# A change to a kernel

A Trainium2 kernel in Tile. Each change is traced through the code before it is run; then its result is given, and at the end why.

## The inputs

From the reference program:

~~~python
D_MODEL = 2048
BATCH = 1
SEQ = 256
DEPTH = 1
CHUNK = 64
M_WIDTH = D_MODEL // 2
R_WIDTH = D_MODEL - M_WIDTH
M_HEADS = 4
M_HEAD_DIM = M_WIDTH // M_HEADS
R_BLOCKS = 8
R_BLOCK_DIM = R_WIDTH // R_BLOCKS
CONV_WIDTH = 4
LRU_C = 8.0
N_GROUPS = 4
EXPERTS_PER_GROUP = 8
N_EXPERTS = N_GROUPS * EXPERTS_PER_GROUP
TOP_K = 2
D_EXPERT = D_MODEL // 4
MOE_BLOCK = 128
EPS = 1e-6
IN_SPLITS = [M_WIDTH, M_WIDTH, M_WIDTH, M_WIDTH, M_HEADS, M_HEADS, R_WIDTH, R_WIDTH]
IN_WIDTH = sum(IN_SPLITS)
kernel_name = 'hybrid_mlstm_rglru_hmoe_block'
_first_inputs = setup_inputs
_narrow_inputs = setup_inputs
~~~

The reference program's inputs, by name, type and shape:

~~~text
x: float32 [1, 256, 2048]
c: float32 [1, 2048]
w_ada: float32 [1, 2048, 12288]
b_ada: float32 [1, 12288]
w_in: float32 [1, 2048, 6152]
b_gates: float32 [1, 8]
conv_qk: float32 [1, 4, 2048]
mh_norm_g: float32 [1, 1024]
lru_conv_w: float32 [1, 4, 1024]
lru_conv_b: float32 [1, 1024]
w_lru_a: float32 [1, 8, 128, 128]
b_lru_a: float32 [1, 1024]
w_lru_x: float32 [1, 8, 128, 128]
b_lru_x: float32 [1, 1024]
lru_lambda: float32 [1, 1024]
lru_norm_g: float32 [1, 1024]
w_out: float32 [1, 2048, 2048]
w_group: float32 [1, 2048, 4]
b_group: float32 [1, 4]
w_router: float32 [1, 2048, 32]
b_router: float32 [1, 32]
w_e_gate: float32 [1, 32, 2048, 512]
w_e_up: float32 [1, 32, 2048, 512]
w_e_down: float32 [1, 32, 512, 2048]
final_g: float32 [2048]
~~~

## The kernel

This version passes the check below.

~~~python
from collections import deque
import numpy as np
import concourse.bass as bass
import concourse.tile as tile
from concourse import mybir
from concourse.bass import ds
from concourse._compat import with_exitstack
F32 = mybir.dt.float32
F32R = mybir.dt.float32r
I32 = mybir.dt.int32
AF = mybir.ActivationFunctionType
OP = mybir.AluOpType
AX = mybir.AxisListType
D = 2048
S = 256
NE = 32
FE = 512
EPS = 1e-6
ROUNDS = [[(30, 2), (31, 2)]]
ROUNDS += [[(0, 3), (15, 1)], [(7, 2), (14, 2)], [(1, 3), (16, 1)], [(2, 3), (17, 1)], [(8, 2), (13, 2)],
           [(3, 3), (18, 1)], [(4, 3), (19, 1)], [(9, 2), (12, 2)], [(5, 3), (20, 1)], [(10, 2), (11, 2)],
           [(22, 1), (23, 1), (24, 1), (25, 1)], [(6, 3), (21, 1)]]
LAST = [26, 27, 28, 29]
OVER = [30, 31, 0, 1, 2, 3, 4]
NR = len(ROUNDS)
NB = 1 + 2 * len(OVER)
OVER_AFTER = 2
F1 = 3
MIDS = (5640,)
EARLY = (2,)
THR = 53
ORDER = [(n + i, kk) for n in (0, 2) for kk in range(4) for i in range(2)]
ON_DVE = {2: (), 4: (1, 3), 3: (1, 3), 5: ()}
PREFETCH = 4
C_ID, C_SEL, C_LT, C_ONE, C_MASK, C_IOTA, C_SLOT = 0, 128, 176, 304, 432, 688, 817
C_E32 = C_SLOT + NR
C_KEY = C_E32 + 32
C_P = C_KEY + 64
C_TAB = C_P + 1
C_R8 = C_TAB + 384
C_RB = C_R8 + 8
C_KC = C_RB + NR
C_B0 = C_KC + 2
NCONST = C_B0 + 2
def constants():
    c = np.zeros((128, NCONST), np.float32)
    p = np.arange(128)
    c[:, C_ID:C_ID + 128] = np.eye(128)
    c[:, C_LT:C_LT + 128] = p[:, None] < p[None, :]
    c[:, C_ONE:C_ONE + 128] = 1.0
    for m in range(8):
        c[m::32, C_SEL + m] = 1.0
    c[:, C_SEL + 11] = 1.0
    c[:, C_MASK:C_MASK + 256] = np.where(np.arange(256)[None, :] >= p[:, None], 0.0, -1e30)
    c[:, C_IOTA:C_IOTA + 129] = np.arange(129)[None, :]
    c[:, C_SLOT:C_SLOT + NR] = p[:, None] + 128 * np.arange(NR)[None, :]
    e = np.arange(32)
    c[:, C_E32:C_E32 + 32] = e
    mul = np.where(e < 2, 0.0, 32.0)
    add = np.where(e < 2, -1.0 - e, 31.0 - e)
    c[:, C_KEY:C_KEY + 32] = mul
    c[:, C_KEY + 32:C_KEY + 64] = add
    c[:32, C_KC] = mul
    c[:32, C_KC + 1] = add
    c[:, C_P] = p
    base, cap, osh = np.zeros(32), np.zeros(32), np.zeros(32)
    for r, members in enumerate(ROUNDS):
        col = 0
        for rank, tiles in members:
            base[rank], cap[rank] = 128 * r + 32 * col, 32 * tiles
            col += tiles
        assert col == 4
    for i, rank in enumerate(LAST):
        base[rank], cap[rank] = 128 * NR + 32 * i, 32
    for i, rank in enumerate(OVER):
        osh[rank] = 128 * NR + 128 + 256 * i - cap[rank] - base[rank]
    for i, t in enumerate((base, cap, osh)):
        c[:32, C_TAB + 128 * i:C_TAB + 128 * i + 128] = t[:, None]
    c[:, C_B0:C_B0 + 2] = 1 + base[30:32]
    c[:, C_R8:C_R8 + 8] = 8 - np.arange(8)
    c[:, C_RB:C_RB + NR] = 128 * np.arange(NR)
    return c
@with_exitstack
def block_kernel(ctx, tc, x, c, w_ada, b_ada, w_in, b_gates, vec_a, vec_b, w_lru_a, w_lru_x, w_out,
                 w_rt, b_rt, w_e_gate, w_e_up, w_e_down, const, out):
    nc = tc.nc
    V, A, G, PE, SP = nc.vector, nc.scalar, nc.gpsimd, nc.tensor, nc.sync
    sb = ctx.enter_context(tc.tile_pool(name="sb", bufs=1))
    psum = ctx.enter_context(tc.tile_pool(name="psum", bufs=1, space=bass.MemoryType.PSUM))
    ctx.enter_context(tc.manual_schedule(engines={mybir.EngineType.SP, mybir.EngineType.PE}))
    def pa(shape=(128, 512), name="pa"):
        return psum.tile(list(shape), F32, name=name, tag="a", bufs=6)
    def pb(shape=(128, 512), name="pb"):
        return psum.tile(list(shape), F32, name=name, tag="b", bufs=2)
    def w2(shape, name, dt=F32):
        return sb.tile(list(shape), dt, name=name, tag="w2", bufs=8)
    def st(shape, name, tag=None, bufs=1, dt=F32):
        return sb.tile(list(shape), dt, name=name, tag=tag or name, bufs=bufs)
    def small(shape, name):
        return st([128] + shape, name)
    def tcopy(o, i):
        V.tensor_copy(o, i)
    side = deque()
    sums = deque()
    def step():
        for q in (sums, side):
            if q:
                g = q.popleft()
                if next(g, "end") != "end":
                    q.append(g)
    def drain():
        while side or sums:
            step()
    ring = deque(st([128, 4, 512], f"ring{i}") for i in range(8))
    def chunk(src, cond=None):
        t = ring[0]
        ring.rotate(-1)
        if cond is None:
            SP.dma_start(t, src)
        else:
            SP.dma_start(t, src, cond=cond)
        return t
    cs = st([128, NCONST], "cs")
    c_sb = st([128, 16], "c_sb")
    X = st([128, 2, D], "X", "S1")
    SP.dma_start(c_sb, c.rearrange("(p k) -> p k", k=16))
    ident = cs[:, C_ID:C_ID + 128]
    ones = cs[:, C_ONE:C_ONE + 128]
    va = w2([128, 128], "va")
    vb = w2([32, 128], "vb")
    bg = st([128, 8], "bg")
    brt = st([128, 36], "brt")
    wg = st([128, 16, 8], "wg")
    wlru = st([128, 2, 8, 128], "wlru", "V8")
    wr = st([128, 16, 36], "wr")
    arow = {}
    def ada_start(sec):
        b = st([128, 512], "brow", bufs=2)
        V.memset(b, 0.0)
        A.dma_start(b[0:4, :], b_ada[sec * D:sec * D + D].rearrange("(a n) -> a n", a=4))
        arow[sec] = b
    A.dma_start(cs[:, :C_LT], const[:, :C_LT])
    ada_start(1)
    ada_start(0)
    A.dma_start(va, vec_a)
    A.dma_start(vb, vec_b)
    A.dma_start(bg, b_gates.to_broadcast([128, 8]))
    A.dma_start(brt, b_rt.to_broadcast([128, 36]))
    epsc = st([128, 2], "epsc")
    V.memset(epsc[:, 0:1], EPS)
    V.memset(epsc[:, 1:2], 1e-30)
    eps = epsc[:, 0:1]
    th = st([128, 16], "th16")
    A.activation(th, c_sb, AF.Tanh, scale=0.5)
    V.scalar_tensor_tensor(th, th, 1.0, c_sb, op0=OP.add, op1=OP.mult)
    cz = st([128, 16, 36], "cz")
    V.memset(cz, 0.0)
    V.tensor_scalar(cz[:, :, 3], th, 0.5, None, op0=OP.mult)
    oz = cs[:, C_SEL + 8:C_SEL + 44]
    ada = st([128, 6, 16], "ada")
    adx = st([128, 2, 16], "adx")
    def ada_w(sec, n, kk):
        col = sec * D + n * 512
        return chunk(w_ada[:, col:col + 512].rearrange("(p k) n -> p k n", k=16)[:, kk * 4:kk * 4 + 4])
    def ada_now(sec, n, ps):
        for kk in range(4):
            w = ada_w(sec, n, kk)
            for j in range(4):
                PE.matmul(ps[32 * j:32 * j + 32], cz[:, kk * 4 + j, 3 - n:35 - n], w[:, j], start=kk == 0, stop=kk == 3)
            yield
    def ada_quarters(sec, n, ps):
        row = w2([128, 512], "row")
        V.tensor_tensor(row, ps, arow[sec], op=OP.add)
        yield
        pc = pb([128, 4])
        for j in range(4):
            js = slice(j * 128, j * 128 + 128)
            PE.matmul(pc[:, j:j + 1], row[:, js], cs[:, C_SEL + n:C_SEL + n + 1], start=True, stop=True)
        one = 1.0 if sec == 1 else 0.0
        V.tensor_scalar(ada[:, sec, n * 4:n * 4 + 4], pc, one, None, op0=OP.add)
    def ada_sum(sec, n, acc, ps):
        yield
        if acc is not None:
            PE.matmul(ps[0:32], oz[:, 3 - n:35 - n], acc, start=False, stop=True, skip_group_check=True)
        if n < 3:
            return
        row = w2([128, 512], "row")
        V.tensor_tensor(row, ps, arow[sec], op=OP.add)
        yield
        one = 1.0 if sec in (1, 4) else 0.0
        for o, perm in ((ada[:, sec], False),) + (((adx[:, sec - 3], True),) if sec in (3, 4) else ()):
            pc = pb([128, 4, 4])
            for j in range(4):
                PE.matmul(pc[:, :, j], row[:, j::4] if perm else row[:, j * 128:j * 128 + 128],
                          cs[:, C_SEL:C_SEL + 4], start=True, stop=True)
            V.tensor_scalar(o, pc.rearrange("p a b -> p (a b)"), one, None, op0=OP.add)
            yield
    def ada_later():
        for sec in (2, 4, 3, 5):
            ada_start(sec)
            ps = pa()
            accs = {}
            for n, kk in ORDER:
                if kk == 0 and n in ON_DVE[sec]:
                    accs[n] = st([128, 512], "acc", bufs=2)
                acc = accs.get(n)
                w = ada_w(sec, n, kk)
                for j in range(4):
                    k = kk * 4 + j
                    if acc is None:
                        PE.matmul(ps[32 * j:32 * j + 32], cz[:, k, 3 - n:35 - n], w[:, j], start=k < 4 and n == 0,
                                  stop=n == 2 and kk == 3 and 3 in ON_DVE[sec] or n == 3 and kk == 3)
                    elif k == 0:
                        V.tensor_scalar(acc, w[:, j], cz[:, k, 3:4], None, op0=OP.mult)
                    else:
                        V.scalar_tensor_tensor(acc, w[:, j], cz[:, k, 3:4], acc, op0=OP.mult, op1=OP.add)
                if kk == 3 and (acc is not None or n == 3):
                    sums.append(ada_sum(sec, n, acc, ps))
                yield
    later = ada_later()
    def bcast(cols, pool=pb):
        p = pool([128, 4, 128])
        for j in range(4):
            PE.transpose(p[:, j], cols[:, j:j + 1].to_broadcast([128, 128]), ident)
        return p.rearrange("p a b -> p (a b)")
    def rstd_of(ss, n, name):
        r = st(list(ss.shape), name)
        A.activation(r, ss, AF.Sqrt, scale=1.0 / n, bias=eps[:ss.shape[0]])
        V.reciprocal(r, r)
        return r
    ss1 = st([128, 2], "ss1")
    xT = st([128, 16, S], "xT", "S2")
    def load_x():
        for h in range(2):
            SP.dma_start(X[:, h], x[h * 128:(h + 1) * 128])
        for h in range(2):
            A.activation(xT[:, 8 * h:8 * h + 8].rearrange("p a b -> p (a b)"), X[:, h], AF.Square,
                         accum_out=ss1[:, h:h + 1])
        r1 = rstd_of(ss1, D, "r1")
        for h in range(2):
            V.tensor_scalar(X[:, h], X[:, h], r1[:, h:h + 1], None, op0=OP.mult)
    def x_transposed(k0):
        for k in range(k0, k0 + 4, 2):
            p = pb([128, 2, S])
            for i in range(2):
                for h in range(2):
                    PE.transpose(p[:, i, h * 128:h * 128 + 128], X[:, h, (k + i) * 128:(k + i + 1) * 128], ident)
            for i in range(2):
                A.activation(xT[:, k + i], p[:, i], AF.Copy, scale=ada[:, 1, k + i:k + i + 1])
    HH = st([128, 16, S], "HH", "S3", dt=F32R)
    HL = st([128, 16, S], "HL", "S4", dt=F32R)
    def modulate(n):
        for k in range(4 * n, 4 * n + 4):
            A.activation(HH[:, k], xT[:, k], AF.Identity, bias=ada[:, 0, k:k + 1])
            V.scalar_tensor_tensor(HL[:, k], xT[:, k], ada[:, 0, k:k + 1], HH[:, k], op0=OP.add, op1=OP.subtract)
    col = st([128, 160], "col")
    hb = st([128, 3, 8], "hb")
    ls4 = st([128, 2, 8], "ls4")
    msel = st([4, 4, 128], "msel")
    cw_qk = lambda tap, ch: col[:, tap * 16 + ch:tap * 16 + ch + 1]
    cw_r = lambda tap, ch: col[:, 64 + tap * 8 + ch:64 + tap * 8 + ch + 1]
    cb_r = lambda ch: col[:, 96 + ch:97 + ch]
    lng = lambda ch: col[:, 128 + ch:129 + ch]
    def log_sigmoid(o, z, name):
        sh = list(z.shape)
        m, e, w, q = (st(sh, f"{name}{i}") for i in range(4))
        V.tensor_scalar(m, z, -1.0, None, op0=OP.mult)
        V.tensor_tensor(m, z, m, op=OP.min)
        A.activation(e, m, AF.Exp)
        V.tensor_scalar(w, e, 1.0, None, op0=OP.add)
        V.tensor_scalar(q, w, -1.0, None, op0=OP.add)
        V.tensor_tensor(q, e, q, op=OP.subtract)
        V.reciprocal(e, w)
        V.tensor_tensor(q, q, e, op=OP.mult)
        A.activation(w, w, AF.Ln)
        V.tensor_tensor(q, w, q, op=OP.add)
        V.tensor_scalar(m, z, 0.0, None, op0=OP.min)
        V.tensor_tensor(o, m, q, op=OP.subtract)
    def vectors():
        p = pb([128, 160])
        PE.transpose(p[:, :128], va, ident)
        PE.transpose(p[:, 128:160], vb, ident[:32, :32])
        tcopy(col, p)
        V.tensor_scalar(hb[:, 0:2], col[:, 104:120], 0.5, None, op0=OP.mult)
        V.tensor_scalar(hb[:, 2], col[:, 136:144], 0.5, None, op0=OP.mult)
    def decay():
        log_sigmoid(ls4[:, 0], col[:, 120:128], "lsl")
        V.tensor_scalar(ls4[:, 0], ls4[:, 0], 4.0, None, op0=OP.mult)
        V.tensor_scalar(ls4[:, 1], ls4[:, 0], -1.0, None, op0=OP.mult)
        V.tensor_scalar(msel, ident[:4, :4, None].to_broadcast([4, 4, 128]), -1.0, None, op0=OP.mult)
    mx = st([4, S], "mx")
    gcols = st([128, 2, 2, 4], "gcols")
    def gates():
        wz = w2([128, 16, 32], "wz")
        V.memset(wz, 0.0)
        tcopy(wz[:, :, 0:8], wg)
        yield
        z = st([128, 2, 8], "gz")
        p = pb([128, S])
        for k in range(16):
            o = p[32 * (k % 4):32 * (k % 4) + 32]
            PE.matmul(o, wz[:, k], HH[:, k].bitcast(F32), start=k < 4, stop=False)
            PE.matmul(o, wz[:, k], HL[:, k].bitcast(F32), start=False, stop=k >= 12)
        zr = w2([128, S], "zr")
        tcopy(zr, p)
        yield
        p = pb([128, 2, 8])
        for h in range(2):
            PE.matmul(p[:, h], zr[:, h * 128:h * 128 + 128], cs[:, C_SEL:C_SEL + 8], start=True, stop=True)
        V.tensor_tensor(z, p, bg[:, None].to_broadcast([128, 2, 8]), op=OP.add)
        lf = st([128, 2, 4], "lf")
        log_sigmoid(lf, z[:, :, 4:8], "lsf")
        yield
        gl, fa, om = (w2([4, 2, S], n) for n in ("gl", "fa", "om"))
        for i, t in enumerate((z[:, :, 0:4], lf)):
            p = pb([4, S])
            for h in range(2):
                PE.transpose(p[:, h * 128:h * 128 + 128], t[:, h], ident)
            tcopy(gl[:, i], p)
        V.memset(om[:, 0], 1.0)
        V.tensor_tensor_scan(fa[:, 0], om[:, 0], gl[:, 1], 0.0, op0=OP.mult, op1=OP.add)
        V.tensor_tensor(fa[:, 1], gl[:, 0], fa[:, 0], op=OP.subtract)
        V.tensor_tensor_scan(mx, om[:, 0], fa[:, 1], 0.0, op0=OP.mult, op1=OP.max)
        V.tensor_tensor(om[:, 1], fa[:, 0], mx, op=OP.add)
        A.activation(om[:, 1], om[:, 1], AF.Exp, scale=-1.0)
        yield
        p = pb([128, 2, 2, 4])
        for i, q in enumerate((fa, om)):
            for h in range(2):
                PE.transpose(p[:, i, h], q[:, 1, h * 128:h * 128 + 128], ident[:4, :4])
        tcopy(gcols, p)
    def split(s):
        ws = st([128, 2, 512], "ws", bufs=5, dt=F32R)
        A.activation(ws[:, 0], s, AF.Copy)
        V.tensor_tensor(ws[:, 1], s, ws[:, 0], op=OP.subtract)
        return ws[:, 0], ws[:, 1]
    def by_channel(ps, kk, col0, mid=None):
        w = chunk(w_in[kk * 512:kk * 512 + 512, col0:col0 + 512].rearrange("(k p) n -> p k n", p=128))
        for j in range(4):
            if mid and j == 1:
                mid()
            wh, wl = split(w[:, j])
            k = kk * 4 + j
            for ch in range(4):
                o = ps[ch // 2][:, ch % 2]
                cc = slice(ch * 128, ch * 128 + 128)
                PE.matmul(o, wh[:, cc], HH[:, k], start=k == 0 and ch % 2 == 0, stop=False, skip_group_check=True)
                PE.matmul(o, wh[:, cc], HL[:, k], start=False, stop=False, skip_group_check=True)
                PE.matmul(o, wl[:, cc], HH[:, k], start=False, stop=k == 15, skip_group_check=True)
    def by_token(ps, w, AH, AL, ka, first, last, mid=None):
        for j in range(4):
            if mid and j == 2:
                mid()
            wh, wl = split(w[:, j])
            for h in range(2):
                t = slice(h * 128, h * 128 + 128)
                PE.matmul(ps[h], AH[:, ka + j, t], wh, start=first and j == 0, stop=False)
                PE.matmul(ps[h], AL[:, ka + j, t], wh, start=False, stop=False)
                PE.matmul(ps[h], AH[:, ka + j, t], wl, start=False, stop=last and j == 3)
    done = [0]
    def between():
        step()
        done[0] += 1
        for _ in range((done[0] < THR) + (done[0] < 37 and done[0] % 6 == 0)):
            next(later, None)
    def w_in_group(col0, evac):
        ps = [pa([128, 2, S]) for _ in range(2)]
        for kk in range(4):
            by_channel(ps, kk, col0, step if col0 in MIDS else None)
            between()
        for ch in range(4):
            evac(ch, ps[ch // 2][:, ch % 2])
    def conv(o, ps, w, bias):
        if bias is None:
            A.activation(o, ps, AF.Copy, scale=w(3))
        else:
            A.activation(o, ps, AF.Identity, scale=w(3), bias=bias)
        for tap in (2, 1, 0):
            s = 3 - tap
            V.scalar_tensor_tensor(o[:, s:], ps[:, :S - s], w(tap), o[:, s:], op0=OP.mult, op1=OP.add)
    def evac_xr(g):
        def f(ch, ps):
            n = g * 4 + ch
            conv(XR[:, n], ps, lambda tap: cw_r(tap, n), cb_r(n))
        return f
    def evac_gr(g):
        def f(ch, ps):
            n = g * 4 + ch
            t = w2([128, S], "t1")
            u = w2([128, S], "t2")
            A.activation(t, ps, AF.Square, scale=0.044715 ** 0.5)
            V.scalar_tensor_tensor(u, t, 1.0, ps, op0=OP.add, op1=OP.mult)
            A.activation(u, u, AF.Tanh, scale=0.7978845608028654)
            V.scalar_tensor_tensor(GR[:, n], u, 1.0, ps, op0=OP.add, op1=OP.mult)
        return f
    def lru(g):
        for m in range(2):
            ns = (4 * g + 2 * m, 4 * g + 2 * m + 1)
            pz = [pb([128, 2, S]) for _ in range(2)]
            for gi in range(2):
                for i, n in enumerate(ns):
                    PE.matmul(pz[gi][:, i], wlru[:, gi, n], XR[:, n], start=True, stop=True)
            tx, a, tt, a2 = (LT[:, m, i] for i in range(4))
            for i, n in enumerate(ns):
                A.activation(a2[:, i], pz[0][:, i], AF.Tanh, scale=0.5, bias=hb[:, 0, n:n + 1])
                A.activation(tx[:, i], pz[1][:, i], AF.Tanh, scale=0.5, bias=hb[:, 1, n:n + 1])
            for i, n in enumerate(ns):
                A.activation(a[:, i], a2[:, i], AF.Exp, scale=ls4[:, 0, n:n + 1], bias=ls4[:, 0, n:n + 1])
                A.activation(tt[:, i], a2[:, i], AF.Tanh, scale=ls4[:, 1, n:n + 1], bias=ls4[:, 1, n:n + 1])
            yield
        tx, a, tt, a2 = (LT[:, :, i].rearrange("p m b s -> p m (b s)") for i in range(4))
        A.activation(a2, a, AF.Square)
        V.scalar_tensor_tensor(tt, a2, 1.0, tt, op0=OP.add, op1=OP.mult)
        A.activation(tt, tt, AF.Sqrt, scale=0.0625, bias=epsc[:, 1:2])
        xr = XR[:, 4 * g:4 * g + 4].rearrange("p (m b) s -> p m (b s)", m=2)
        V.scalar_tensor_tensor(tx, tx, 1.0, xr, op0=OP.add, op1=OP.mult)
        V.tensor_tensor(tx, tx, tt, op=OP.mult)
        for n in range(4):
            V.tensor_tensor_scan(XR[:, 4 * g + n], LT[:, n // 2, 1, n % 2], LT[:, n // 2, 0, n % 2], 0.0,
                                 op0=OP.mult, op1=OP.add)
        yield
    def lru_norm():
        sq = []
        for pair in range(4):
            a = XR[:, 2 * pair:2 * pair + 2]
            V.tensor_tensor(a, a, GR[:, 2 * pair:2 * pair + 2], op=OP.mult)
            sq.append(w2([128, 512], "sq"))
            A.activation(sq[-1], a.rearrange("p a b -> p (a b)"), AF.Square)
        yield
        for pair in range(4):
            pq = pb()
            PE.matmul(pq, ones, sq[pair], start=True, stop=True)
            A.activation(sq[pair], pq, AF.Sqrt, scale=1.0 / 128, bias=eps)
        yield
        for pair in range(4):
            V.reciprocal(sq[pair], sq[pair])
            for i, n in enumerate((2 * pair, 2 * pair + 1)):
                V.scalar_tensor_tensor(GR[:, n], XR[:, n], lng(n), sq[pair][:, i * S:i * S + S], op0=OP.mult, op1=OP.mult)
            yield
    def evac_qk(which, g):
        def f(ch, ps):
            n = g * 4 + ch
            t = w2([128, S], "t1")
            u = w2([128, S], "t2")
            conv(t, ps, lambda tap: cw_qk(tap, which * 8 + n), None)
            A.activation(u, t, AF.Tanh, scale=0.5)
            V.scalar_tensor_tensor(QK[:, which, n], u, 1.0, t, op0=OP.add, op1=OP.mult)
        return f
    dn = st([128, 4, 8], "dn")
    PT = {}
    def scores(hd):
        mask = cs[:, C_MASK:C_MASK + 256]
        pm = pb([128, S])
        PE.matmul(pm, msel[:, hd], mx, start=True, stop=True)
        P = PT[hd] = w2([128, 384], "P")
        V.tensor_tensor(P[:, :256], pm, mask, op=OP.add)
        V.tensor_tensor(P[:, 256:], pm[:, 128:], mask[:, :128], op=OP.add)
        for h in range(2):
            r = P[:, :256] if h == 0 else P[:, 256:]
            A.activation(r, r, AF.Exp, bias=gcols[:, 0, h, hd:hd + 1])
        pS = pb([128, 384])
        for h in range(2):
            o = pS[:, :256] if h == 0 else pS[:, 256:]
            for d in range(2):
                PE.matmul(o, QK[:, 1, hd * 2 + d, h * 128:h * 128 + 128], QK[:, 0, hd * 2 + d, h * 128:],
                          start=d == 0, stop=d == 1)
        V.scalar_tensor_tensor(P, pS, 1.0 / 64, P, op0=OP.mult, op1=OP.mult)
        yield
    def values(hd):
        P = PT[hd]
        for t in range(2):
            po = pb([128, 257])
            for h in range(t + 1):
                lh = P[:, t * 128:t * 128 + 128] if h == 0 else P[:, 256:]
                PE.matmul(po, lh, va_aug[:, h, hd], start=h == 0, stop=h == t)
            i = hd * 2 + t
            tcopy(HR[:, t, hd], po[:, :256])
            tcopy(dn[:, 0, i:i + 1], po[:, 256:257])
            j = w2([128, 256], "tj")
            A.activation(j, HR[:, t, hd], AF.Square, accum_out=dn[:, 1, i:i + 1])
            tcopy(dn[:, 2, i:i + 1], gcols[:, 1, t, hd:hd + 1])
        yield
        if hd < 3:
            return
        V.tensor_scalar(dn[:, 3], dn[:, 0], -1.0, None, op0=OP.mult)
        V.tensor_tensor(dn[:, 0], dn[:, 0], dn[:, 3], op=OP.max)
        V.tensor_tensor(dn[:, 0], dn[:, 0], dn[:, 2], op=OP.max)
        V.reciprocal(dn[:, 0], dn[:, 0])
        V.tensor_tensor(dn[:, 1], dn[:, 1], dn[:, 0], op=OP.mult)
        V.tensor_tensor(dn[:, 1], dn[:, 1], dn[:, 0], op=OP.mult)
        A.activation(dn[:, 1], dn[:, 1], AF.Sqrt, scale=1.0 / 256, bias=eps)
        V.reciprocal(dn[:, 1], dn[:, 1])
        V.tensor_tensor(dn[:, 0], dn[:, 0], dn[:, 1], op=OP.mult)
        for i in range(8):
            V.tensor_scalar(HR[:, i % 2, i // 2], HR[:, i % 2, i // 2], dn[:, 0, i:i + 1], None, op0=OP.mult)
    def evac_o(g):
        def f(ch, ps):
            A.activation(TO[:, g * 4 + ch], ps, AF.Tanh, scale=0.5)
        return f
    def ym():
        for n in range(8):
            p = pb([128, S])
            for t in range(2):
                PE.transpose(p[:, t * 128:t * 128 + 128], HR[:, t, n // 2, (n % 2) * 128:(n % 2) * 128 + 128], ident)
            V.scalar_tensor_tensor(TO[:, n], TO[:, n], 1.0, p, op0=OP.add, op1=OP.mult)
            A.activation(YM[:, 0, n], TO[:, n], AF.Copy, scale=hb[:, 2, n:n + 1])
            V.scalar_tensor_tensor(YM[:, 1, n], TO[:, n], hb[:, 2, n:n + 1], YM[:, 0, n], op0=OP.mult,
                                   op1=OP.subtract)
            if n % 2:
                yield
    first = [(4104, evac_xr(0)), (4616, evac_xr(1)), (5128, evac_gr(0))]
    pss = [[pa([128, 2, S]) for _ in range(2)] for _ in first]
    for sec in (1, 0):
        ps = pb()
        for i, _ in enumerate(ada_now(sec, 0, ps)):
            if sec == 0 and i == 2:
                vectors()
                x_transposed(0)
        if sec == 1:
            load_x()
        for _ in ada_quarters(sec, 0, ps):
            pass
    modulate(0)
    for kk in range(4):
        go = lambda i, mid=None: by_channel(pss[i], kk, first[i][0], mid)
        if kk == 3:
            for i in range(3):
                go(i)
            decay()
            SP.dma_start(wlru[:, 0], w_lru_a.rearrange("n c d -> c n d"))
            SP.dma_start(wlru[:, 1], w_lru_x.rearrange("n c d -> c n d"))
            SP.dma_start(cs[:, C_LT:], const[:, C_LT:])
            SP.dma_start(wg, w_in[:, 4096:4104].rearrange("(k p) n -> p k n", p=128))
            SP.dma_start(wr, w_rt.rearrange("(k p) n -> p k n", p=128))
            break
        pss1 = [pb() for _ in range(2)]
        a1, a0 = (ada_now(sec, kk + 1, p) for sec, p in zip((1, 0), pss1))
        q1, q0 = (ada_quarters(sec, kk + 1, p) for sec, p in zip((1, 0), pss1))
        go(0)
        for _ in range(3):
            next(a1)
        go(1)
        next(a1)
        next(q1)
        next(a1, None)
        next(a0)
        next(a0)
        next(q1, None)
        x_transposed(4 * kk + 4)
        early = kk in EARLY
        if early:
            go(2)
        next(a0)
        next(a0)
        next(q0)
        def mid():
            next(q0, None)
            modulate(kk + 1)
        if early:
            mid()
        else:
            go(2, mid)
    XG = st([128, 2, 8, S], "XG", "S1")
    XR, GR = XG[:, 0], XG[:, 1]
    LT = st([128, 2, 4, 2, S], "LT", "S2")
    for (_, evac), ps in zip(first, pss):
        for ch in range(4):
            evac(ch, ps[ch // 2][:, ch % 2])
    side.append(g for i in range(2) for g in lru(i))
    w_in_group(5640, evac_gr(1))
    drain()
    side += [gates(), lru_norm()]
    QK = st([128, 2, 8, S], "QK", "S2")
    for which in range(2):
        for g in range(2):
            w_in_group(which * 1024 + g * 512, evac_qk(which, g))
    drain()
    side += [scores(hd) for hd in range(4)]
    va_aug = st([128, 2, 4, 257], "va_aug", "V8")
    V.memset(va_aug[:, :, :, 256:257], 1.0)
    for g in range(2):
        ps = [pa() for _ in range(2)]
        for kk in range(4):
            w = chunk(w_in[kk * 512:kk * 512 + 512, 2048 + g * 512:2560 + g * 512]
                      .rearrange("(k p) n -> p k n", p=128))
            by_token(ps, w, HH, HL, kk * 4, kk == 0, kk == 3)
            between()
        for h in range(2):
            A.activation(va_aug[:, h, 2 * g:2 * g + 2, 0:256], ps[h].rearrange("p (a b) -> p a b", a=2), AF.Copy)
    HR = XR.rearrange("p (t h a) s -> p t h (a s)", t=2, h=4)
    drain()
    TO = st([128, 8, S], "TO", "S2")
    side += [values(hd) for hd in range(4)]
    w_in_group(3072, evac_o(0))
    w_in_group(3584, evac_o(1))
    YR = st([128, 2, 8, S], "YR", "S4", dt=F32R)
    for k in range(8):
        A.activation(YR[:, 0, k], GR[:, k], AF.Copy)
        V.tensor_tensor(YR[:, 1, k], GR[:, k], YR[:, 0, k], op=OP.subtract)
    YM = st([128, 2, 8, S], "YM", "S3", dt=F32R)
    drain()
    side.append(ym())
    ss2 = st([128, 2, 4], "ss2")
    lg = st([128, 2, 36], "lg")
    plg = pa([128, 2, 36])
    shw = st([128, 36], "shw")
    def w_out_chunk(ps, n, kk):
        w = chunk(w_out[kk * 512:kk * 512 + 512, n * 512:n * 512 + 512].rearrange("(k p) n -> p k n", p=128))
        Y = YM if kk < 2 else YR
        by_token(ps, w, Y[:, 0], Y[:, 1], kk % 2 * 4, kk == 2, kk == 1, step)
        between()
    def gate_row(n):
        g1 = w2([128, 512], "g1")
        A.activation(g1, bcast(ada[:, 2, n * 4:n * 4 + 4]), AF.Copy)
        return g1
    def residual(ps, n, g1):
        ns = slice(n * 512, n * 512 + 512)
        for h in range(2):
            t = w2([128, 512], "t512")
            V.tensor_tensor(t, ps[h], g1, op=OP.mult)
            V.tensor_tensor(X1[:, h, ns], X1[:, h, ns], t, op=OP.add)
            A.activation(t, X1[:, h, ns], AF.Square, accum_out=ss2[:, h, n:n + 1])
    def router(n):
        yield
        xts = []
        for i in range(2):
            p = pb([128, 2, S])
            xt = w2([128, 2, S], "xt")
            k = n * 4 + i * 2
            for j in range(2):
                for h in range(2):
                    PE.transpose(p[:, j, h * 128:h * 128 + 128], X1[:, h, (k + j) * 128:(k + j + 1) * 128], ident)
            V.tensor_tensor(xt, p, ada[:, 4, k:k + 2, None].to_broadcast([128, 2, S]), op=OP.mult)
            xts.append(xt)
            yield
        for i in range(2):
            for j in range(2):
                k = n * 4 + i * 2 + j
                for h in range(2):
                    PE.matmul(plg[:, h], xts[i][:, j, h * 128:h * 128 + 128], wr[:, k], start=k == 0 and h == 0,
                              stop=k == 15, skip_group_check=True)
    def shift_logits():
        yield
        while sums:
            yield
        psh = pb([128, 36])
        for k in range(16):
            PE.matmul(psh, ada[:, 3, k:k + 1].to_broadcast([128, 128]), wr[:, k], start=k == 0, stop=k == 15)
        V.tensor_tensor(shw, psh, brt, op=OP.add)
        yield
    ps = [[pa() for _ in range(2)] for _ in range(2)]
    for kk in (2, 3):
        for n in range(2):
            w_out_chunk(ps[n], n, kk)
    drain()
    X1 = st([128, 2, D], "X1", "S2")
    for h in range(2):
        G.dma_start(X1[:, h], x[h * 128:(h + 1) * 128])
    for n in range(2):
        w_out_chunk(ps[n], n, 0)
        g1 = gate_row(n)
        w_out_chunk(ps[n], n, 1)
        residual(ps[n], n, g1)
        side.append(router(n))
    side.append(shift_logits())
    for n in (2, 3):
        ps = [pa() for _ in range(2)]
        for kk in (2, 3, 0):
            w_out_chunk(ps, n, kk)
        g1 = gate_row(n)
        w_out_chunk(ps, n, 1)
        if n == 3:
            drain()
        residual(ps, n, g1)
        if n == 2:
            side.append(router(n))
    def fill(n=1):
        for _ in range(n):
            step()
            next(later, None)
    for i, _ in enumerate(router(3)):
        if i == 1:
            fill()
    fill(F1)
    ssum = st([128, 2], "ssum")
    V.tensor_reduce(ssum, ss2, axis=AX.X, op=OP.add)
    r2 = rstd_of(ssum, D, "r2")
    for h in range(2):
        V.scalar_tensor_tensor(lg[:, h], plg[:, h], r2[:, h:h + 1], shw, op0=OP.mult, op1=OP.add)
    def bc(a, n):
        return a[:, :, None].to_broadcast([128, 2, n])
    rev = cs[:, None, C_R8:C_R8 + 8].to_broadcast([128, 2, 8])
    def first_max(hot, m, p, n, name):
        V.tensor_reduce(m, p, axis=AX.X, op=OP.max)
        q = small([2, n], name + "q")
        V.tensor_tensor(q, p, bc(m, n), op=OP.is_equal)
        V.tensor_tensor(q, q, rev[:, :, :n], op=OP.mult)
        i = small([2], name + "i")
        V.tensor_reduce(i, q, axis=AX.X, op=OP.max)
        V.tensor_tensor(hot, rev[:, :, :n], bc(i, n), op=OP.is_equal)
    def softmax(e, l, m, n, name):
        V.tensor_tensor(e, l, bc(m, n), op=OP.subtract)
        A.activation(e, e, AF.Exp)
        t = small([2], name + "s")
        V.tensor_reduce(t, e, axis=AX.X, op=OP.add)
        V.reciprocal(t, t)
        V.tensor_tensor(e, e, bc(t, n), op=OP.mult)
    hg = small([2, 4], "hg")
    gm = small([2], "gm")
    first_max(hg, gm, lg[:, :, 0:4], 4, "gf")
    le4 = small([2, 4, 8], "le4")
    hg4 = hg[:, :, :, None].to_broadcast([128, 2, 4, 8])
    V.tensor_tensor(le4, lg[:, :, 4:36].rearrange("p h (g e) -> p h g e", g=4), hg4, op=OP.mult)
    el, el2 = small([2, 8], "el"), small([2, 8], "el2")
    V.tensor_reduce(el, le4.rearrange("p h g e -> p h e g"), axis=AX.X, op=OP.add)
    h1, h2 = small([2, 8], "h1"), small([2, 8], "h2")
    m1, m2 = small([2], "m1"), small([2], "m2")
    first_max(h1, m1, el, 8, "e1")
    V.scalar_tensor_tensor(el2, h1, -1e30, el, op0=OP.mult, op1=OP.add)
    first_max(h2, m2, el2, 8, "e2")
    wt = small([2, 2], "wt")
    def choice_weights():
        gp, ep, t = small([2, 4], "gp"), small([2, 8], "ep"), small([2, 8], "ept")
        softmax(gp, lg[:, :, 0:4], gm, 4, "gs")
        softmax(ep, el, m1, 8, "es")
        pg, p1, p2, sw = (small([2], n) for n in ("pg", "p1", "p2", "sw"))
        V.tensor_reduce(pg, gp, axis=AX.X, op=OP.max)
        V.tensor_reduce(p1, ep, axis=AX.X, op=OP.max)
        V.tensor_tensor(t, ep, h2, op=OP.mult)
        V.tensor_reduce(p2, t, axis=AX.X, op=OP.add)
        V.tensor_tensor(sw, p1, p2, op=OP.add)
        V.reciprocal(sw, sw)
        V.tensor_tensor(sw, sw, pg, op=OP.mult)
        V.tensor_tensor(wt[:, 0], p1, sw, op=OP.mult)
        V.tensor_tensor(wt[:, 1], p2, sw, op=OP.mult)
    M = small([2, 2, 4, 8], "M")
    for i, hh in enumerate((h1, h2)):
        V.tensor_tensor(M[:, i], hg4, hh[:, :, None, :].to_broadcast([128, 2, 4, 8]), op=OP.mult)
    Mf = M.rearrange("p i h g e -> p i h (g e)")
    MS = small([2, 32], "MS")
    V.tensor_tensor(MS, Mf[:, 0], Mf[:, 1], op=OP.add)
    XN = st([128, 2, 4, 4, 128], "XN", "S1")
    def normed(kk):
        for h in range(2):
            s = X1[:, h, kk * 512:kk * 512 + 512].rearrange("t (p j) -> t j p", j=4)
            A.activation(XN[:, h, kk], s, AF.Copy, scale=r2[:, h:h + 1])
    def one_hot(posc, first=0):
        iota = cs[:, C_IOTA + first:C_IOTA + first + 128]
        one = w2([128, 2, 128], "one")
        two = st([128, 2, 128], "two", bufs=2)
        for h in range(2):
            V.tensor_scalar(one[:, h], iota, posc(0, h), None, op0=OP.is_equal)
            V.scalar_tensor_tensor(two[:, h], iota, posc(1, h), one[:, h], op0=OP.is_equal, op1=OP.add)
        return two
    def gather(which):
        XE = [st([128, 8, 128], f"XE{i}", "ws", bufs=5) for i in range(2)]
        for kk in range(4):
            p = pb([128, 4, 128])
            for j in range(4):
                for h in range(2):
                    PE.matmul(p[:, j], XN[:, h, kk, j], which[:, h], start=h == 0, stop=h == 1)
            for j in range(4):
                k = kk * 4 + j
                if j % 2:
                    A.activation(XE[k // 8][:, k % 8], p[:, j], AF.Identity, scale=adx[:, 1, k:k + 1],
                                 bias=adx[:, 0, k:k + 1])
                else:
                    V.tensor_scalar(XE[k // 8][:, k % 8], p[:, j], adx[:, 1, k:k + 1], adx[:, 0, k:k + 1],
                                    op0=OP.mult, op1=OP.add)
            yield XE
    for kk in range(4):
        normed(kk)
    pcnt = pb([128, 33], name="pcnt")
    for h in range(2):
        PE.matmul(pcnt[:, 0:32], ones, MS[:, h], start=h == 0, stop=h == 1)
    for h in range(2):
        PE.matmul(pcnt[:32, 32:33], MS[:, h], ones[:, 0:1], start=h == 0, stop=h == 1)
    ppre = pb([128, 2, 32])
    lt = cs[:, C_LT:C_LT + 128]
    PE.matmul(ppre[:, 0], lt, MS[:, 0], start=True, stop=True)
    PE.matmul(ppre[:, 1], lt, MS[:, 1], start=True, stop=False)
    PE.matmul(ppre[:, 1], ones, MS[:, 0], start=False, stop=True)
    cnt = small([33], "cnt")
    tcopy(cnt[:, 0:32], pcnt[:, 0:32])
    keyc = st([32, 1], "keyc")
    V.tensor_scalar(keyc, pcnt[:32, 32:33], cs[:32, C_KC:C_KC + 1], cs[:32, C_KC + 1:C_KC + 2], op0=OP.mult, op1=OP.add)
    key = small([32], "key")
    V.tensor_tensor(key, cnt[:, 0:32], cs[:, C_KEY:C_KEY + 32], op=OP.mult)
    V.tensor_tensor(key, key, cs[:, C_KEY + 32:C_KEY + 64], op=OP.add)
    cmp = st([32, 32], "cmp")
    V.tensor_scalar(cmp, key[:32], keyc, None, op0=OP.is_lt)
    pre = small([2, 32], "pre")
    tcopy(pre, ppre)
    pre0, posx, pos0 = small([2, 2], "pre0"), small([2, 2, 2], "posx"), small([2, 2], "pos0")
    V.tensor_tensor(pre0, pre[:, :, 0:2], cs[:, None, C_B0:C_B0 + 2].to_broadcast([128, 2, 2]), op=OP.add)
    V.scalar_tensor_tensor(pre0, pre[:, :, 0:2], 64.0, pre0, op0=OP.is_lt, op1=OP.mult)
    for i in range(2):
        V.tensor_tensor(posx[:, i], Mf[:, i, :, 0:2], pre0, op=OP.mult)
    V.tensor_reduce(pos0, posx, axis=AX.X, op=OP.add)
    gather0 = gather(one_hot(lambda i, h: pos0[:, i, h:h + 1], 1))
    prk = pb([32, 32])
    PE.matmul(prk, ones[:32, :32], cmp, start=True, stop=True)
    hot = st([32, 32], "hot")
    V.tensor_scalar(hot, prk, cs[:32, C_P:C_P + 1], None, op0=OP.is_equal)
    XE = next(gather0)
    ptab = pb([128, 3, 32])
    for i in range(3):
        PE.matmul(ptab[:, i], cs[:32, C_TAB + 128 * i:C_TAB + 128 * i + 128], hot, start=True, stop=True)
    tab = small([3, 32], "tab")
    tcopy(tab, ptab)
    posf = small([2, 32], "posf")
    tabb = lambda i: tab[:, i:i + 1].to_broadcast([128, 2, 32])
    V.tensor_tensor(posf, pre, tabb(1), op=OP.is_ge)
    V.tensor_tensor(posf, posf, tabb(2), op=OP.mult)
    V.tensor_tensor(posf, posf, pre, op=OP.add)
    V.tensor_tensor(posf, posf, tabb(0), op=OP.add)
    pm2 = small([2, 2, 32], "pm2")
    for i in range(2):
        V.tensor_tensor(pm2[:, i], Mf[:, i], posf, op=OP.mult)
    PW = small([2, 2, 2], "PW")
    V.tensor_reduce(PW[:, 0], pm2, axis=AX.X, op=OP.add)
    choice_weights()
    tcopy(PW[:, 1], wt)
    posr = small([4, NR], "posr")
    V.tensor_tensor(posr, PW[:, 0].rearrange("p i h -> p (i h)")[:, :, None].to_broadcast([128, 4, NR]),
                    cs[:, None, C_RB:C_RB + NR].to_broadcast([128, 4, NR]), op=OP.subtract)
    fill(16)
    drain()
    g2 = st([128, D], "g2", "V8")
    def g2_rows(n):
        A.activation(g2[:, n * 512:n * 512 + 512], bcast(ada[:, 5, n * 4:n * 4 + 4]), AF.Copy)
    eidf = st([32, 2], "eidf")
    j32 = st([32, 32], "j32")
    V.scalar_tensor_tensor(j32, hot, 1.0, cs[:32, C_E32:C_E32 + 32], op0=OP.mult, op1=OP.mult, accum_out=eidf[:, 0:1])
    V.scalar_tensor_tensor(j32, hot, 1.0, cnt[:32, 0:32], op0=OP.mult, op1=OP.mult, accum_out=eidf[:, 1:2])
    eidr = st([1, 2, 32], "eidr")
    eid = st([1, 2, 32], "eid", dt=I32)
    rows = [st([128, 2, S], f"rows{q}", "brow", bufs=2) for q in range(2)]
    def tables():
        peid = pb([1, 2, 32])
        for i in range(2):
            PE.transpose(peid[:, i], eidf[:, i:i + 1], ident[:32, :32])
        tcopy(eidr, peid)
        tcopy(eid, eidr)
        for q in range(2):
            p = pb([128, 2, S])
            for i in range(2):
                for h in range(2):
                    PE.transpose(p[:, i, h * 128:h * 128 + 128],
                                 PW[:, q, i, h:h + 1].to_broadcast([128, 128]), ident)
            A.activation(rows[q], p, AF.Copy)
    C2 = st([128, 2, S], "C2", "msel", dt=F32R)
    def spread(slot, C):
        cw = w2([128, 2, S], "cw")
        w = st([128, 2], "sw_", bufs=2)
        for i in range(2):
            V.scalar_tensor_tensor(cw[:, i], rows[0][:, i], slot, rows[1][:, i], op0=OP.is_equal, op1=OP.mult,
                                   accum_out=w[:, i:i + 1])
        V.tensor_tensor(w[:, 0:1], w[:, 0:1], w[:, 1:2], op=OP.add)
        V.tensor_scalar(cw[:, 0], rows[0][:, 0], slot, None, op0=OP.is_equal)
        V.scalar_tensor_tensor(C, rows[0][:, 1], slot, cw[:, 0], op0=OP.is_equal, op1=OP.add)
        return C, w[:, 0:1]
    late = deque()
    def experts(members, XE, Cw, done=None, ahead=iter(()), before=iter(())):
        def prod(o, lhs, part, kk, first, last):
            ws = [(m[0], m[1], m[2](part, kk)) for m in members]
            for j in range(4):
                for c0, width, w in ws:
                    PE.matmul(o[c0:c0 + width], lhs(kk, j)[:, c0:c0 + width], w[:, j], start=first and j == 0,
                              stop=last and j == 3)
            while late:
                late.popleft()()
        def combine(n, pd):
            ns = slice(n * 512, n * 512 + 512)
            C, sw = Cw
            y = w2([128, 512], "y")
            V.scalar_tensor_tensor(y, pd, sw, g2[:, ns], op0=OP.mult, op1=OP.mult)
            ys = [w2([128, 512], f"ys{i}", F32R) for i in range(2)]
            A.activation(ys[0], y, AF.Copy)
            V.tensor_tensor(ys[1], y, ys[0], op=OP.subtract)
            def f():
                for h in range(2):
                    pc = pa()
                    for q in range(2):
                        PE.matmul(pc, C[:, h * 128:h * 128 + 128], ys[q], start=q == 0, stop=q == 1)
                    V.tensor_tensor(X1[:, h, ns], X1[:, h, ns], pc, op=OP.add)
                    if done:
                        done(h, n)
            late.append(f)
        pg_, pu = pa(), pa()
        for o, part in ((pg_, 0), (pu, 1)):
            for kk in range(4):
                next(before, None)
                prod(o, lambda a, b: XE[a // 2][:, (a * 4 + b) % 8], part, kk, kk == 0, kk == 3)
        hs = w2([128, 512], "hs")
        A.activation(hs, pg_, AF.Silu)
        V.tensor_tensor(hs, hs, pu, op=OP.mult)
        got = next(ahead, None)
        got = next(ahead, got)
        p = pb([128, 4, 128])
        for f in range(4):
            PE.transpose(p[:, f], hs[:, f * 128:f * 128 + 128], ident)
        hT = w2([128, 4, 128], "hT")
        A.activation(hT, p, AF.Copy)
        for got in ahead:
            pass
        for n in range(4):
            pd = pa()
            prod(pd, lambda a, b: hT[:, b], 2, n, True, True)
            combine(n, pd)
        return got
    def weights(e, cond=None):
        cache = {}
        def f(part, kk):
            if (part, kk) not in cache:
                if part == 2:
                    s = w_e_down[e].rearrange("a (f p) n -> p (a f) n", p=128)[:, :, kk * 512:kk * 512 + 512]
                else:
                    s = (w_e_gate, w_e_up)[part][e].rearrange("a (k p j) n -> p (a k) j n", p=128, j=4)[:, kk]
                count[0] += 1
                if count[0] in (3, 5):
                    more = st([128, 2, 4, 512], f"more{count[0]}", "S4" if count[0] == 3 else "S3")
                    ring.extendleft(more[:, i] for i in range(2))
                cache[part, kk] = chunk(s, cond)
            return cache[part, kk]
        return f
    count = [0]
    def members_of(r):
        ms, c0 = [], 0
        for rank, tiles in ROUNDS[r]:
            if rank >= 30:
                w = weights(ds(rank - 30, 1))
            else:
                e = SP.value_load(eid[0:1, 0, rank:rank + 1], min_val=0, max_val=NE - 1)
                n = SP.value_load(eid[0:1, 1, rank:rank + 1], min_val=0, max_val=S)
                w = weights(ds(e, 1), n > 0)
            for t in range(tiles):
                ms.append((c0, 32, w))
                c0 += 32
        return ms
    def overflow_tables():
        ov = st([1, 2, 32], "ov")
        V.tensor_tensor(ov[:, 0], cnt[0:1, 0:32], tab[0:1, 1], op=OP.is_gt)
        V.tensor_reduce(ov[:, 1, 0:1], ov[:, 0], axis=AX.X, op=OP.max)
        V.tensor_scalar(ov[:, 1, 0:1], ov[:, 1, 0:1], float(NB), None, op0=OP.mult)
        V.tensor_scalar(ov[:, 1, 1:5], eidr[:, 1, LAST[0]:LAST[0] + 4], 0.0, None, op0=OP.is_gt)
        V.tensor_reduce(ov[:, 1, 5:6], ov[:, 1, 0:5], axis=AX.X, op=OP.max)
        tcopy(on, ov[:, 1, 5:6])
        tcopy(oe[:, 0, :, 0], eidr[:, 0, LAST[0]:LAST[0] + 4])
        tcopy(oe[:, 1, :, 0], ov[:, 1, 1:5])
        for i, rank in enumerate(OVER):
            cap = 64 if rank >= 30 else 96
            for b in (2 * i + 1, 2 * i + 2):
                tcopy(oe[:, 0, :, b], eidr[:, 0, rank:rank + 1].to_broadcast([1, 4]))
                V.tensor_scalar(oe[:, 1, :, b], eidr[:, 1, rank:rank + 1].to_broadcast([1, 4]),
                                float(cap + 128 * (b - 2 * i - 1)), None, op0=OP.is_gt)
        V.tensor_scalar(opos, PW[:, 0].rearrange("p i h -> p (i h)"), float(-128 * NR), None, op0=OP.add)
        V.tensor_scalar(oslot, cs[:, C_P:C_P + 1], float(128 * NR), None, op0=OP.add)
    on = st([1, 1], "on", dt=I32)
    oe = st([1, 2, 4, NB], "oe", dt=I32)
    opos = small([4], "opos")
    oslot = small([1], "oslot")
    def overflow(C):
        nov = nc.values_load(on, min_val=0, max_val=NB, skip_runtime_bounds_check_because="it is 0, 1 or NB")
        with tc.For_i(0, nov, 1) as b:
            ms = []
            for m in range(4):
                e = SP.value_load(oe[0:1, 0, m, ds(b, 1)], min_val=0, max_val=NE - 1)
                more = SP.value_load(oe[0:1, 1, m, ds(b, 1)], min_val=0, max_val=1)
                ms.append((32 * m, 32, weights(ds(e, 1), more > 0)))
            for XE in gather(one_hot(lambda i, h: opos[:, i * 2 + h:i * 2 + h + 1])):
                pass
            experts(ms, XE, spread(oslot, C))
            while late:
                late.popleft()()
            V.tensor_scalar(opos, opos, -128.0, None, op0=OP.add)
            V.tensor_scalar(oslot, oslot, 128.0, None, op0=OP.add)
    ss3 = st([128, 2, 4], "ss3")
    fg = {}
    def finish(h, n):
        ns = slice(n * 512, n * 512 + 512)
        if h == 0:
            fg[n] = bcast(col[:, 144 + n * 4:148 + n * 4])
        j = w2([128, 512], "j3")
        A.activation(j, X1[:, h, ns], AF.Square, accum_out=ss3[:, h, n:n + 1])
        V.tensor_tensor(X1[:, h, ns], X1[:, h, ns], fg[n], op=OP.mult)
    def hot_of(r):
        return one_hot(lambda i, h: posr[:, i * 2 + h, r:r + 1])
    def spread_of(r):
        return spread(cs[:, C_SLOT + r:C_SLOT + r + 1], C2[:, r % 2])
    Cw = []
    def begin():
        next(gather0)
        yield
        next(gather0)
        yield
        next(gather0)
        yield
        tables()
        yield
        for n in range(4):
            g2_rows(n)
            if n == 1:
                Cw.extend(spread_of(0))
                yield
        yield
        overflow_tables()
    ms = members_of(0)
    for r in range(NR):
        last = r == NR - 1
        if last:
            ahead = iter(())
        else:
            hot_r = hot_of(r + 1)
            ahead = gather(hot_r)
        XE_next = experts(ms, XE, Cw, finish if last else None, ahead, begin() if r == 0 else iter(()))
        XE = XE_next
        if not last:
            Cw = spread_of(r + 1)
            ms = members_of(r + 1)
        if r == OVER_AFTER:
            while late:
                late.popleft()()
            heads = [m for i, m in enumerate(ms) if i == 0 or ms[i - 1][2] is not m[2]]
            ahead_of = [(p_, kk, m) for p_ in range(2) for kk in range(4) for m in heads]
            for p_, kk, m in ahead_of[:PREFETCH]:
                m[2](p_, kk)
            kept = [ring.pop() for _ in range(PREFETCH)]
            overflow(C2[:, r % 2])
            ring.extend(reversed(kept))
    while late:
        late.popleft()()
    s3 = st([128, 2], "s3")
    for h in range(2):
        V.tensor_reduce(s3[:, h:h + 1], ss3[:, h], axis=AX.X, op=OP.add)
    r3 = rstd_of(s3, D, "r3")
    for h in range(2):
        for n in range(2):
            ns = slice(n * 1024, n * 1024 + 1024)
            if n == 0:
                A.activation(X1[:, h, ns], X1[:, h, ns], AF.Copy, scale=r3[:, h:h + 1])
            else:
                V.tensor_scalar(X1[:, h, ns], X1[:, h, ns], r3[:, h:h + 1], None, op0=OP.mult)
            (SP, A)[n].dma_start(out[h * 128:(h + 1) * 128, ns], X1[:, h, ns])
def arrays_of(inputs):
    a = {k: np.ascontiguousarray(np.asarray(v)) for k, v in inputs.items()}
    rows = lambda n: a[n][0].reshape(-1, 128)
    return {
        "x": a["x"][0], "c": a["c"][0], "w_ada": a["w_ada"][0], "b_ada": a["b_ada"][0], "w_in": a["w_in"][0],
        "b_gates": a["b_gates"],
        "vec_a": np.concatenate([rows(n) for n in ("conv_qk", "lru_conv_w", "lru_conv_b", "b_lru_a", "b_lru_x",
                                                   "lru_lambda")]),
        "vec_b": np.concatenate([rows(n) for n in ("lru_norm_g", "mh_norm_g")]
                                + [a["final_g"].reshape(16, 128)]),
        "w_lru_a": a["w_lru_a"][0], "w_lru_x": a["w_lru_x"][0], "w_out": a["w_out"][0],
        "w_rt": np.concatenate([a["w_group"][0], a["w_router"][0]], axis=1),
        "b_rt": np.concatenate([a["b_group"], a["b_router"]], axis=1),
        "w_e_gate": a["w_e_gate"][0], "w_e_up": a["w_e_up"][0], "w_e_down": a["w_e_down"][0],
        "const": constants(),
    }
def kernel(**inputs):
    import concourse.bacc as bacc
    from concourse.bass_utils import run_bass_kernel_spmd
    nc = bacc.Bacc("TRN2", target_bir_lowering=False, num_devices=1)
    arrays, args = {}, []
    for name, a in arrays_of(inputs).items():
        arrays[f"in_{name}_dram"] = a
        args.append(nc.dram_tensor(f"in_{name}_dram", a.shape, mybir.dt.from_np(a.dtype), kind="ExternalInput").ap())
    args.append(nc.dram_tensor("out_0_dram", (S, D), F32, kind="ExternalOutput").ap())
    with tile.TileContext(nc) as tc:
        block_kernel(tc, *args)
    r = run_bass_kernel_spmd(nc, [arrays], core_ids=[0])
    return r.results[0]["out_0_dram"].reshape(1, S, D)
~~~

## The check

Each version is built for the chip and then run in the instruction-level simulator with its race detector on. The run must end, and the outputs must be finite and agree with the reference within bounds. A version can fail by a data race, a semaphore race, a deadlock, NaN or inf, wrong values, a read of memory that it has not written, or a refusal by the build. The simulator fills memory that was never written with NaN and refuses most reads of bytes that still belong to an earlier tile. Tile gives a tile its slot at its first write; tiles of one tag take their slots in the order in which the code first writes them, while other ready work may be reordered; a deadlock over slots is found when the kernel is built.

## Change 1, to the kernel above

~~~diff
--- before.py
+++ after.py
@@ -181,7 +181,10 @@
     def ada_sum(sec, n, acc, ps):
         yield
         if acc is not None:
-            PE.matmul(ps[0:32], oz[:, 3 - n:35 - n], acc, start=False, stop=True, skip_group_check=True)
+            for j in range(4):
+                js = slice(j * 128, j * 128 + 128)
+                PE.matmul(ps[32 * j:32 * j + 32, js], oz[:, 3 - n:35 - n], acc[:, js], start=False, stop=True,
+                          skip_group_check=True)
         if n < 3:
             return
         row = w2([128, 512], "row")
@@ -386,12 +389,7 @@
     def evac_gr(g):
         def f(ch, ps):
             n = g * 4 + ch
-            t = w2([128, S], "t1")
-            u = w2([128, S], "t2")
-            A.activation(t, ps, AF.Square, scale=0.044715 ** 0.5)
-            V.scalar_tensor_tensor(u, t, 1.0, ps, op0=OP.add, op1=OP.mult)
-            A.activation(u, u, AF.Tanh, scale=0.7978845608028654)
-            V.scalar_tensor_tensor(GR[:, n], u, 1.0, ps, op0=OP.add, op1=OP.mult)
+            A.activation(GR[:, n], ps, AF.Gelu_apprx_tanh)
         return f
     def lru(g):
         for m in range(2):
@@ -411,7 +409,7 @@
         tx, a, tt, a2 = (LT[:, :, i].rearrange("p m b s -> p m (b s)") for i in range(4))
         A.activation(a2, a, AF.Square)
         V.scalar_tensor_tensor(tt, a2, 1.0, tt, op0=OP.add, op1=OP.mult)
-        A.activation(tt, tt, AF.Sqrt, scale=0.0625, bias=epsc[:, 1:2])
+        A.activation(tt, tt, AF.Sqrt, scale=0.25, bias=epsc[:, 1:2])
         xr = XR[:, 4 * g:4 * g + 4].rearrange("p (m b) s -> p m (b s)", m=2)
         V.scalar_tensor_tensor(tx, tx, 1.0, xr, op0=OP.add, op1=OP.mult)
         V.tensor_tensor(tx, tx, tt, op=OP.mult)
@@ -441,10 +439,8 @@
         def f(ch, ps):
             n = g * 4 + ch
             t = w2([128, S], "t1")
-            u = w2([128, S], "t2")
             conv(t, ps, lambda tap: cw_qk(tap, which * 8 + n), None)
-            A.activation(u, t, AF.Tanh, scale=0.5)
-            V.scalar_tensor_tensor(QK[:, which, n], u, 1.0, t, op0=OP.add, op1=OP.mult)
+            A.activation(QK[:, which, n], t, AF.Silu)
         return f
     dn = st([128, 4, 8], "dn")
     PT = {}
@@ -464,7 +460,7 @@
             for d in range(2):
                 PE.matmul(o, QK[:, 1, hd * 2 + d, h * 128:h * 128 + 128], QK[:, 0, hd * 2 + d, h * 128:],
                           start=d == 0, stop=d == 1)
-        V.scalar_tensor_tensor(P, pS, 1.0 / 64, P, op0=OP.mult, op1=OP.mult)
+        V.scalar_tensor_tensor(P, pS, 1.0 / 16, P, op0=OP.mult, op1=OP.mult)
         yield
     def values(hd):
         P = PT[hd]
@@ -643,9 +639,16 @@
         yield
         while sums:
             yield
+        u = small([2, 36], "shu")
+        for g in range(2):
+            t = w2([128, 8, 36], "sht")
+            gs = slice(8 * g, 8 * g + 8)
+            V.tensor_tensor(t, wr[:, gs], ada[:, 3, gs, None].to_broadcast([128, 8, 36]), op=OP.mult)
+            V.tensor_reduce(u[:, g], t.rearrange("p k n -> p n k"), axis=AX.X, op=OP.add)
+        yield
         psh = pb([128, 36])
-        for k in range(16):
-            PE.matmul(psh, ada[:, 3, k:k + 1].to_broadcast([128, 128]), wr[:, k], start=k == 0, stop=k == 15)
+        for g in range(2):
+            PE.matmul(psh, ones, u[:, g], start=g == 0, stop=g == 1)
         V.tensor_tensor(shw, psh, brt, op=OP.add)
         yield
     ps = [[pa() for _ in range(2)] for _ in range(2)]
~~~

### Trace

1. The diff, in order.
 - `ada_sum`: one [32 x 512] matmul into `ps[0:32]` becomes four [32 x 128] matmuls, into `ps[32*j:32*j+32, js]`. One PSUM bank of tag "a", all four quadrants.
 - `evac_gr`: two w2 tiles and four instructions become one ACT instruction, PSUM to `GR[:, n]`.
 - `lru`: the Sqrt scale goes from 0.0625 to 0.25.
 - `evac_qk`: tile `t2` and two instructions become one Silu into `QK[:, which, n]`.
 - `scores`: the factor goes from 1/64 to 1/16.
 - `shift_logits`: 16 matmuls become two products (w2 tile `sht`), two reductions into `shu` [128,2,36], one more yield, and two matmuls against `ones`.

2. `ada_sum` arithmetic. `oz` is `cs[:, C_SEL+8:C_SEL+44]`, and its only set column is C_SEL+11, index 3. The slice `3-n:35-n` puts that column at n, so strip j receives the column sums in row 32j+n. For n=1 the slice is 2:34, for n=3 it is 0:32, both inside 36. Formerly all 512 columns went to row n of strip 0. Now columns 0:128 go to row n, 128:256 to row 32+n, 384:512 to row 96+n. Does the consumer still add them? `PE.matmul(pc[:, :, j], row[...], cs[:, C_SEL:C_SEL + 4])` contracts over partitions, and `c[m::32, C_SEL + m] = 1.0` selects rows m, 32+m, 64+m and 96+m. The sum of the four strips is unchanged per column. With perm, `row[:, j::4]` still takes single columns over all strips, so it holds too.

3. Written bits in that bank. `ORDER` starts (0,0), (1,0), (0,1), and ends (2,3), (3,3). The start flag is `k < 4 and n == 0`, so each strip j gets one start, over all 512 columns, at trip (0,0). For sections 4 and 3, n=1 and n=3 live in `acc`. The n=1 sum is queued only after trip (1,3), long after the starts. As the Trainium skill's PSUM page states, a start clears the bank on the quadrants it writes, and a matmul without it adds where the bit is set. Every new output is on set bits, and no later start hits the bank within the section. All writers are PE, in program order, each contracting over all 128 partitions, so no two row tiles meet.

4. Group bookkeeping. The new matmuls say `stop=True`, after which n=2 goes on with `start=False`. Could strips 1 to 3 now be refused where only strip 0 was touched before? They carry `skip_group_check=True` as the strip 0 matmul did, and strip 0 was followed by the same unskipped n=2 matmuls. The new part is that each of these matmuls is 128 columns wide. The real last stop, `n == 2 and kk == 3 and 3 in ON_DVE[sec]`, covers each strip in full. The checker's own lines are not printed; a small doubt remains.

5. `acc` lifetime. `acc[:, js]` has four readers in place of one, all in the same generator step; `bufs=2` serves n=1 and n=3 of a section. The read stays behind the last DVE accumulation by the data dependency. Closed.

6. `evac_gr` value. Before: u = (0.044715x²+1)x, then (tanh(0.79788u)+1)x, twice the tanh-form gelu. Now it is gelu itself, half the former GR. Who absorbs the 2? In `lru`, tt is (a²+1) times the tanh, that is 1-a². Its root was scaled sqrt(0.0625)=0.25, now sqrt(0.25)=0.5, so tx·tt doubles. `tensor_tensor_scan` is linear in its second input with initial 0.0, so XR doubles. `lru_norm` uses only XR·GR after `V.tensor_tensor(a, a, GR...)`: 2 × 1/2 = 1, and its eps sees the same square. Both `lru(i)` groups and both `evac_gr` groups are changed through the shared function.

7. `evac_gr` legality. ACT reads PSUM fp32 and writes SBUF fp32. The ScalarE page names a set for gelu_apprx_tanh, separate from the plain gelu one, so the function exists; the enum's spelling in this library is not printed. Sets needed: those for exp with tanh, sqrt, ln, silu and this one, under the 8 of the activation-table page. The fit error on silicon is a few ulp by budget; the simulator's formula is not shown. Is GR free when written? `XG` has tag S1 over `X`, whose last reads are the transposes in `x_transposed`; the first write to XG, now possibly by ACT alone for GR, still takes the slot through the tile release.

8. `evac_qk` and `scores`. Before: (tanh(t/2)+1)t = 2·silu(t) for both q and k, a factor 4 in pS. Now silu on each side: 4/64 = 1/16. Equal. QK is read nowhere else: `scores` takes `QK[:, 1, ...]` and `QK[:, 0, ...]` only. The Silu depends on the last `V.scalar_tensor_tensor` of `conv`, on tile `t`, which is tracked. Silu is already in use in `experts`.

9. `shift_logits` shapes. `wr[:, gs]` is [128,8,36]; `ada[:, 3, gs, None]` is [128,8,1], broadcast to 36. The "p k n -> p n k" view reduces over k to [128,36], matching `u[:, g]`. g=0 covers k 0:8, g=1 covers 8:16. `ones` as stationary gives out[m, n] = sum over p of u[p, g, n], same in all rows m. Former value: sum over k, p of ada[p,3,k]·wr[p,k,n]. Equal apart from fp32 summation order.

10. Reads in that block. `wr` is loaded by the SP DMA before the break at kk==3. `ada[:, 3]` is read at the same generator step as before, just past `while sums: yield`. `ones` sits at C_ONE=304, above C_LT=176, loaded by the same later DMA; `lru_norm` used it earlier. `u` is written by both reductions before the PE reads. Does the extra yield let `lg` be computed before `shw`? For n==3, `drain()` empties `side` before `residual`, and `lg` comes after; closed.

11. w2 slots. `sht` is 8·36·4 = 1152 bytes, under the 2048-byte slot (`wz` is 2048). Over the 8 slots: router(0) takes four steps, and two chunks of n=1 give 2+2 steps, so it is finished when router(1) and the shift are appended. Around `sht` live are at most router(1)'s two `xt`, one `g1`, and one or two `sht`: five of eight. `sums` is empty there, so no `row` is held. Each `sht` has only DVE readers. No cycle. Removing `t2` tiles only frees slots.

12. SBUF sum, near the limit. Ring 65536, S1 to S4 65536, cs 5344 (1336 words), ws 20480, w2 16384, V8 8224, brow 4096, acc 4096, cz and wr 4608, msel/C2 2048, two 2048, col 640, wg 512, mx 1024: 200576. The remaining small tiles, padded to 32 bytes, add 8224: 208800. With `shu` 288: 209088, under about 208 KiB. Fits.

13. PSUM. `psh` remains [128,36] in tag "b", now alive over two matmuls and one DVE read inside one step. The DVE reader is ordered by its data dependency. The page's same-bank collision warning is met, since no other engine touches that bank meanwhile.

14. Weighing. No fault follows from the printed lines: the factors of 2 cancel in both places, and strips sum alike. The riskiest new access is the `ada_sum` write into strips 1 to 3, closed by `c[m::32, C_SEL + m] = 1.0` and the starts at trip (0,0). What remains is the build's or simulator's handling of the new gelu function and the narrow `skip_group_check=True` matmuls. The forecast is a pass.

Verdict before the run: it passes the check (chance of passing: 85 in 100).

### Result

The version passed the check.

## Why change 1 passed

A near version deadlocked:

~~~text
DeadlockException: Deadlock detected!
Tile cz_4545 (needed by I-4546, InstTensorTensor from kernel.py::643) is waiting for a slot of tag 'cz' (without tag= or offset=, a tile's tag is its name) of pool 'sb' (bufs=1); all of that tag's slots are held by cz_99.
Tile ws_4683 (needed by I-4684, InstActivation from kernel.py::337) is waiting for a slot of tag 'ws' (without tag= or offset=, a tile's tag is its name) of pool 'sb' (bufs=5); all of that tag's slots are held by ws_4614, ws_4623, ws_4640, ws_4649, ws_4674.
If the tiles on a line above must be live at the same time, raise bufs= for their tag or give some of them another tag.
  line 1070, in kernel: with tile.TileContext(nc) as tc:
~~~

From that version to this one:

~~~diff
--- before.py
+++ after.py
@@ -640,11 +640,14 @@
         while sums:
             yield
-        t = w2([128, 16, 36], "shw16") if False else st([128, 16, 36], "cz")
-        V.tensor_tensor(t, wr, ada[:, 3, :, None].to_broadcast([128, 16, 36]), op=OP.mult)
-        u = small([36], "shu")
-        V.tensor_reduce(u, t.rearrange("p k n -> p n k"), axis=AX.X, op=OP.add)
+        u = small([2, 36], "shu")
+        for g in range(2):
+            t = w2([128, 8, 36], "sht")
+            gs = slice(8 * g, 8 * g + 8)
+            V.tensor_tensor(t, wr[:, gs], ada[:, 3, gs, None].to_broadcast([128, 8, 36]), op=OP.mult)
+            V.tensor_reduce(u[:, g], t.rearrange("p k n -> p n k"), axis=AX.X, op=OP.add)
         yield
         psh = pb([128, 36])
-        PE.matmul(psh, ones, u, start=True, stop=True)
+        for g in range(2):
+            PE.matmul(psh, ones, u[:, g], start=g == 0, stop=g == 1)
         V.tensor_tensor(shw, psh, brt, op=OP.add)
         yield
~~~

The easiest place to break was the tile for the product in `shift_logits`. It now takes `t = w2([128, 8, 36], "sht")`: 1152 bytes in a slot of the eight-slot w2 tag. Its only reader is the following `V.tensor_reduce`, so the slot frees without PE.

The near version used `st([128, 16, 36], "cz")`, a tag with one slot. The message says that cz_4545, needed by an InstTensorTensor, waits for that slot, held by cz_99. The first `cz` tile is still read by `cz[:, k, 3 - n:35 - n]` in `ada_later`. Each section has 16 trips, so section 5 begins at trip 49. Trips 51 to 58 come in the chunks of n=2 and n=3, and the last ones in `fill`. Most of its `cz` reads are thus traced after the product.

PE is under `manual_schedule`, so `PE.matmul(psh, ones, u, ...)` likely stands ahead of those reads. It needs `u`, `u` needs the product, and the product needs the slot that those reads hold. The second line, ws_4683 with all five slots held, is likely the consequence: PE matmuls behind `psh` never release the split weights.

The deciding rule is from the message: a tag's slot must be released before its next tile takes it. Tile found this while building, so nothing reached a chip.

The rescalings balance: 2 × 1/2 in XR·GR, and 4/64 = 1/16 in `scores`.

The trace in hindsight. The forecast was right. Step 11 decided it for the near version's hazard: five of eight w2 slots, and `sht` with only DVE readers, so no cycle. Steps 6 and 8 carried the rescaled values. The SBUF total recounts to 209088 bytes. The run settles two doubts for the build and simulator only: the group check with 128-column stops (step 4), and the spelling and value of `AF.Gelu_apprx_tanh` (step 7). Step 4 rested on checker lines that are not printed, and step 7 left the simulator's formula open. Fit error and table loads on silicon: not run.

To carry over. When a new scratch tile takes a slot in a tag with one buffer, list every later-traced read of the tile that holds it. If such a read sits on an in-order engine behind an instruction that needs the new tile's result, the slot can never be freed.
